# A change to a kernel

A Trainium2 kernel in raw Bass. Each change is traced through the code before it is run; then its result is given, and at the end why.

## The inputs

From the reference program:

~~~python
D_MODEL = 1024
BATCH = 1
SEQ = 256
DEPTH = 2
RMS_EPS = 1e-5
SSD_EXPAND = 2
SSD_INNER = SSD_EXPAND * D_MODEL
SSD_HEAD_DIM = 64
SSD_HEADS = SSD_INNER // SSD_HEAD_DIM
SSD_STATE = 128
SSD_GROUPS = 4
SSD_HPG = SSD_HEADS // SSD_GROUPS
SSD_CONV = 4
SSD_CHUNK = 128
SSD_CONV_CH = SSD_INNER + 2 * SSD_GROUPS * SSD_STATE
ATTN_HEAD_DIM = 128
ATTN_KV_HEADS = D_MODEL // ATTN_HEAD_DIM
ATTN_PATTERNS = ((128, 1), (512, 4), (2048, 16))
ATTN_N_PAT = len(ATTN_PATTERNS)
ATTN_Q_HEADS = ATTN_N_PAT * ATTN_KV_HEADS
ATTN_OUT = ATTN_KV_HEADS * ATTN_HEAD_DIM
ATTN_BLOCK = 128
ROPE_THETA = 500000.0
ROPE_DIM = ATTN_HEAD_DIM // 4
FFN_HIDDEN = -(-8 * D_MODEL // (3 * 256)) * 256
_SEGMENTS = (SSD_INNER, SSD_CONV_CH, SSD_HEADS, ATTN_Q_HEADS * ATTN_HEAD_DIM,
             ATTN_OUT, ATTN_OUT, D_MODEL, D_MODEL)
IN_SPLITS = tuple(int(s) for s in np.cumsum(_SEGMENTS)[:-1])
N_IN = int(sum(_SEGMENTS))
PLE_DIM = 256
MIX_WIDTH = D_MODEL
RET_HEAD_DIM = 128
def setup_inputs(seed=0):
    out = dict(first_inputs(seed))
    for name, value in second_inputs(seed + 1).items():
        if name != "x":
            out[name + "_2"] = value
    return out
def setup_inputs(seed=0):
    import zlib
    import numpy as np
    out = dict(_drawn_inputs(seed))
    spreads = {}
    factors = {'d_skip': 4.931,
     'ssd_norm': 2.779,
     'ret_norm_g_2': 5.82,
     'q_norm_g_2': 8.0,
     'k_norm_g_2': 8.0,
     'ple_norm_g_2': 4.488,
     'rel_bias_2': 6.977}
    for name, (base, spread) in spreads.items():
        noise = np.random.default_rng([zlib.crc32(name.encode()), seed]).standard_normal(out[name].shape)
        drawn = base * np.exp(spread * noise) if base else spread * noise
        out[name] = __import__('jax').numpy.asarray(drawn.astype(out[name].dtype))
    for name, factor in factors.items():
        out[name] = (out[name] * factor).astype(out[name].dtype)
    return out
~~~

## The kernel

This version passes the check below. Parts that the changes do not touch are left out, as marked.

~~~python
from contextlib import ExitStack
import numpy as np
import concourse.bass as bass
from concourse import mybir
F32 = mybir.dt.float32
F32R = mybir.dt.float32r
ALU = mybir.AluOpType
ACT = mybir.ActivationFunctionType
AX = mybir.AxisListType
P = 128
D = 1024
KD = D // P
S = 256
T = S // P
L = 2
INNER, GROUPS, STATE = 2048, 4, 128
HEADS = 32
HPG = HEADS // GROUPS
# ... lines 19 to 23 left out
NEG = -1e30
# ... lines 25 to 29 left out
RING = 3
# ... lines 31 to 43 left out
DOWN_AT = GU_AT + 2 * NGU
SINGLES = 4
DOWN_FULL = (KF - SINGLES) // 2
CHUNKS1 = DOWN_AT + DOWN_FULL + SINGLES
BLOCKS1 = DOWN_AT + KF // 2
assert CHUNKS1 % RING == 0
FULL_AT = DOWN_AT + SINGLES
PAIRED1 = (OUT_AT - 1, GU_AT - 1, CHUNKS1 - 1)
# ... lines 52 to 62 left out
BASE2 = L * CHUNKS1
C_MIX, C_FFN, C_CW, C_CB, C_SN = 0, 8, 16, 112, 136
C_DTB, C_AL, C_DS, C_WDT = 152, 184, 216, 248
N_PAR1 = C_WDT + KD * HEADS
# ... lines 67 to 73 stand in the diff
N_CONST1 = K_HEAD + HEADS
K_ROPE2 = 0
# ... lines 76 to 83 left out
        self.sem, self.base, self.n = sem, 0, 0
    def start(self, base):
        self.base, self.n = base, 0
    def then(self, eng, ins):
        ins.then_inc(self.sem, 1)
        self.n += 1
        eng.wait_ge(self.sem, self.base + self.n)
class Signal:
    def __init__(self, sem, per):
        self.sem, self.per = sem, per
    def at(self, layer, n):
        return layer * self.per + n
def bc(ap, *shape):
    return ap.to_broadcast([P, *shape])
def build(nc, stream, pars, const1, const2, onehot, relb, final_g, ple_g, w_x, out, rev):
    ctx = ExitStack()
    with ctx:
        def sb(name, shape, dt=F32):
            return ctx.enter_context(nc.sbuf_tensor(name, shape, dt))
        def sem(name):
            return ctx.enter_context(nc.semaphore(name))
        W = sb("w_raw", [P, RING, CH])
        WH = sb("w_high", [P, RING, CH], F32R)
        WL = sb("w_low", [P, RING, CH], F32R)
        h = sb("h", [P, T, D])
        uH = sb("u_high", [P, KD, S], F32R)
        uL = sb("u_low", [P, KD, S], F32R)
        b_at = nc.sbuf_base
        bH = sb("b_high", [P, 24, S], F32R)
        bL = sb("b_low", [P, 24, S], F32R)
        con_at = nc.sbuf_base
        con = sb("con", [P, N_CONST1])
        par = sb("par", [P, N_PAR])
# ... lines 117 to 124 stand in the diff
        adt_l = sb("adt_l", [P, T * HEADS], F32R)
        x_at = nc.sbuf_base
        X = sb("scratch", [P, 16384])
        ps = ctx.enter_context(nc.psum_tensor("ps", [P, 8, 512], F32))
# ... lines 129 to 134 stand in the diff
        head_of = con[:, K_HEAD:K_HEAD + HEADS]
        at = [0]
# ... lines 137 to 139 left out
            return X[:, start:start + n]
        def early(name, part, tile, n, dt=F32):
# ... lines 142 to 153 stand in the diff
        Y0 = cut(2048)
        Y = [Y0[:, i * 1024:(i + 1) * 1024].rearrange("p (t n) -> p t n", t=T) for i in range(2)]
        gate_a = Y0.rearrange("p (t n) -> p t n", t=T)
        btok = cut(512).rearrange("p (g n) -> p g n", g=GROUPS)
# ... lines 158 to 162 left out
        sg = Q0[:, 0:1024].rearrange("p (i t n) -> p i t n", i=2, t=T)
        ac = Q0[:, 1024:2048].rearrange("p (i t n) -> p i t n", i=2, t=T)
# ... lines 165 to 172 stand in the diff
        ev = [V0[:, i * 1024:(i + 1) * 1024].rearrange("p (t n) -> p t n", t=T) for i in range(2)]
        ev.append(Y[0])
# ... lines 175 to 181 left out
        cbm = M0.rearrange("p (t g l) -> p t g l", t=T, g=GROUPS)
# ... lines 183 to 185 left out
        at[0] = 0
# ... lines 187 to 191 left out
        kdec_c = con[:, K_KDEC:K_KDEC + 4]
# ... lines 193 to 212 left out
        msc = early("block_scores", 0, 4, 4 * (S + P))
        msc1 = msc[:, 0:4 * S].rearrange("p (h k) -> p h k", h=4)
        msc0 = msc[:, 4 * S:4 * (S + P)].rearrange("p (h k) -> p h k", h=4)
        mpT = early("block_probs_t", 0, 10, 4 * (S + P))
        mpT1 = mpT[:, 0:4 * S].rearrange("p (h k) -> p h k", h=4)
        mpT0 = mpT[:, 4 * S:4 * (S + P)].rearrange("p (h k) -> p h k", h=4)
        sg2 = early("embed_gate", 0, 16, T * D)[:, :].rearrange("p (t n) -> p t n", t=T)
        ple_gain = early("ple_gain", 1, 4, D)[:, :]
        dump = (rt[:, 0, :], rt[:, 1, :], rows2[:, 0, 0:512], rows2[:, 1, 512:1024])
        sq = early("squares", 1, 8, T * D)[:, :].rearrange("p (t n) -> p t n", t=T)
        assert max(used1, at[0]) <= 16384, (used1, at[0])
        sat = [0]
        def tiny(n):
            sat[0] += n
            return small[:, sat[0] - n:sat[0]]
        eps1, eps2 = tiny(1), tiny(1)
        ssum = tiny(T)
        rinv = tiny(T)
        squares4 = tiny(4)
        rinv_in = tiny(T)
        fix, scale2, rinv_g = tiny(T), tiny(T), tiny(T)
        gains = tiny(KD)
        rinv_ff = tiny(T)
        gsum = tiny(T)
        ginv = tiny(T)
        dt = tiny(T * HEADS)
        dtx, dta, dte, dtu, dtd, dtz, dtl = (tiny(T * HEADS) for _ in range(7))
        nega = tiny(HEADS)
        adt = tiny(T * HEADS)
        acum = tiny(3 * HEADS)
        nacum = tiny(T * HEADS)
        spare = tiny(8)
# ... lines 245 to 250 stand in the diff
        azi = tiny(T)
        head_ss = [tiny(T * 4) for _ in range(3)]
        head_mean = tiny(T * 4)
        mmax, mneg, mz = tiny(T * 4), tiny(T * 4), tiny(T * 4)
        ple_ss = tiny(T)
        assert sat[0] <= 1024
        w_loaded = [sem(f"w_loaded{i}") for i in range(RING)]
        high_ready = sem("high_ready")
        split_done = sem("split_done")
        products_done = sem("products_done")
        def signal(name, per):
            return Signal(sem(name), per)
# ... lines 263 to 268 left out
        cumt_ps = signal("cumt_ps", 1)
# ... lines 270 to 272 left out
        xt_ps = signal("xt_ps", GROUPS)
        row_ps = signal("row_ps", 2 * GROUPS)
        state_ps = signal("state_ps", GROUPS)
        yd_ps = signal("yd_ps", 2 * GROUPS)
        off_ps = signal("off_ps", GROUPS)
        yt_ps = signal("yt_ps", 2 * GROUPS)
# ... lines 279 to 300 left out
        cumt_out = signal("cumt_out", 1)
# ... lines 302 to 313 left out
        set_up = sem("set_up")
# ... lines 315 to 332 left out
        xdt_ready = signal("xdt_ready", GROUPS)
        ssd_m = signal("ssd_m", 2 * GROUPS)
        ssd_y = signal("ssd_y", 2 * GROUPS)
        y_scaled = signal("y_scaled", GROUPS)
        y_weighted = signal("y_weighted", 2 * GROUPS)
        conv_done = signal("conv_done", 6)
        y_ready = signal("y_ready", 2 * GROUPS)
        roped = signal("roped", 8)
        att_masked = signal("att_masked", 8)
        att_p = signal("att_p", 8)
        o_ready = signal("o_ready", 8)
# ... lines 344 to 350 stand in the diff
        ret_t_ps = signal("ret_t_ps", 2)
        rev_ps = sem("rev_ps")
# ... lines 353 to 414 left out
        def tok(t):
            return slice(t * P, (t + 1) * P)
        def four(ap):
            return ap.rearrange("p (j n) -> p j n", j=4)
# ... lines 419 to 421 left out
        def _(sp):
# ... lines 423 to 433 left out
            sp.dma_start(con[:, K_MASK:N_CONST1], const1[:, K_MASK:N_CONST1]).then_inc(masks_loaded, 16)
# ... lines 435 to 473 left out
        def _(pe):
# ... lines 475 to 478 left out
            def turn(o, i):
                return nc.tensor.transpose(o, i, ident)
# ... lines 481 to 495 left out
            def ffn_turn(l, q):
# ... lines 497 to 499 left out
                for j in range(4):
                    last = turn(ps[:, 4 + q, tok(j)], h[:, t, tok(4 * i + j)])
                last.then_inc(ffn_cols.sem, 1)
            def before(l, c):
                if c == 0:
                    start_turn(l, 2)
                if c == 2:
# ... lines 507 to 514 left out
                    for t in range(T):
                        last = nc.tensor.matmul(ps[:, 5, tok(t)], rinv_in[:, t:t + 1].to_broadcast([P, P]), ident,
                                                start=True, stop=True)
                    last.then_inc(rinv_ps.sem, 1)
                if c == 3:
                    pe.wait_ge(dtt_out.sem, dtt_out.at(l, 1))
                    pe.wait_ge(rinv_out.sem, rinv_out.at(l, 1))
                    for t in range(T):
                        last = nc.tensor.matmul(ps[:, 5, t * HEADS:(t + 1) * HEADS], dtT[0:HEADS, tok(t)],
                                                ident[0:HEADS, 0:HEADS], start=True, stop=True)
                    last.then_inc(dt_ps.sem, 1)
                if c == 6:
                    pe.wait_ge(ones_ready, 1)
                    pe.wait_ge(adt_ready.sem, adt_ready.at(l, 1))
                    for i, (m, t) in enumerate(((tri_r, 0), (tri_r, 1), (later_r, 0))):
                        o, a = ps[:, 5, i * HEADS:(i + 1) * HEADS], slice(t * HEADS, (t + 1) * HEADS)
                        nc.tensor.matmul(o, m[:, :], adt_h[:, a], start=True, stop=False)
                        last = nc.tensor.matmul(o, m[:, :], adt_l[:, a], start=False, stop=True)
# ... lines 533 to 539 stand in the diff
                    for g in range(GROUPS):
                        last = turn(ps[:, 4, tok(g)], BC[:, g, tok(0)])
                    last.then_inc(btok_ps.sem, 1)
                    for t in range(T):
                        for g in range(GROUPS):
# ... lines 545 to 547 left out
                for g, i in enumerate(XT):
                    if c == 2 * i + 5:
                        pe.wait_ge(conv_act.sem, conv_act.at(l, 3 + g))
                        if g == 0:
                            pe.wait_ge(btok_out.sem, btok_out.at(l, 1))
                            pe.wait_ge(cumt_out.sem, cumt_out.at(l, 1))
                        else:
                            pe.wait_ge(ssd_y.sem, ssd_y.at(l, 2 * g))
                        for t in range(T):
                            for j in range(4):
                                last = turn(ps[:, 4 + t, tok(j)], conv[:, j, tok(t)])
                        last.then_inc(xt_ps.sem, 1)
                    for t, at_c in ((0, 2 * i + 6), (1, 2 * i + 8)):
                        if c == at_c:
                            if t == 1:
                                pe.wait_ge(state_out.sem, state_out.at(l, g + 1))
                            elif g == 0:
                                pe.wait_ge(cb_masked.sem, cb_masked.at(l, 1))
# ... lines 566 to 578 stand in the diff
                        pe.wait_ge(ssd_exp.sem, ssd_exp.at(l, 2 * g + 1))
                        nc.tensor.matmul(ps[:, 6, :], btok[:, g, :], xds, start=True, stop=True).then_inc(state_ps.sem, 1)
                for g, i in enumerate(XT):
                    if c == 2 * i + 13:
                        pe.wait_ge(y_scaled.sem, y_scaled.at(l, g + 1))
                        if g < GROUPS - 1:
                            pe.wait_ge(xdt_ready.sem, xdt_ready.at(l, g + 2))
                        else:
                            pe.wait_ge(ssd_y.sem, ssd_y.at(l, 2 * GROUPS))
                        for t in range(T):
                            for j in range(4):
                                last = turn(ps[:, 4 + t, tok(j)], Y[g % 2][:, t, tok(j)])
                            last.then_inc(yt_ps.sem, 1)
                for g, i in enumerate(XT):
                    for t, at_c in ((0, 2 * i + 9), (1, 2 * i + 10)):
                        if c == at_c:
                            pe.wait_ge(ssd_m.sem, ssd_m.at(l, 2 * g + t + 1))
                            if g:
                                pe.wait_ge(y_weighted.sem, y_weighted.at(l, 2 * g))
                            for e in range(HPG):
                                last = nc.tensor.matmul(ps[:, 4 + t, e * HD:(e + 1) * HD], EM[t][:, e, :],
# ... lines 600 to 621 left out
                for n, s in enumerate(HEAD_AT):
                    hh = n % 4
                    if c == s:
                        pe.wait_ge(qk_out.sem, qk_out.at(l, 4 if n < 4 else 8))
                        if n == 0:
                            pe.wait_ge(y_weighted.sem, y_weighted.at(l, 2 * GROUPS))
# ... lines 628 to 637 left out
                for n, s in enumerate(HEAD_AT):
                    hh = n % 4
                    if c == s + 2:
# ... lines 641 to 645 left out
                        turn(ps[:, 7, tok(2)], sc1[:, tok(1)]).then_inc(pt_ps.sem, 1)
# ... lines 647 to 668 left out
            def by_rows(parts, banks, hi, lo, first, last_k, wait_for, between=None, t0_done=None):
# ... lines 670 to 681 left out
                last.then_inc(products_done, len(parts))
            def by_quarters(parts, banks, hi, lo, last_k, wait_for, quarter_done, turned):
                for q, (t, half) in enumerate(QUARTERS):
                    for slot, ks in parts:
# ... lines 686 to 691 left out
                        if q == 3:
                            last.then_inc(products_done, 1)
# ... lines 694 to 707 left out
            def chunk(l, c):
# ... lines 709 to 712 left out
                pe.wait_ge(split_done, l * CHUNKS1 + c + 1 + RING)
# ... lines 714 to 792 left out
                if c < SSD_AT or GU_AT <= c < DOWN_AT:
                    last.then_inc(products_done, 1)
# ... lines 795 to 898 left out
            def chunk2(l, c):
# ... lines 900 to 905 left out
                pe.wait_ge(split_done, BASE2 + n + 1 + RING)
                if c == PLE_AT:
                    pe.wait_ge(ple_split.sem, ple_split.at(l, 1))
                    for t in range(T):
# ... lines 910 to 915 left out
                        last.then_inc(*((ple_done.sem, 1) if t == 0 else (products_done, 1)))
                elif c < OUT2_AT:
# ... lines 918 to 935 left out
                    last.then_inc(products_done, 1)
# ... lines 937 to 963 left out
        def _(act):
            chain = scalar_chain
            def done(l, c, base=0):
                act.wait_ge(products_done, l * CHUNKS1 + c + 1 + RING)
            def split_high(l, c):
                n = D if DOWN_AT <= c < FULL_AT else CH
                act.wait_ge(w_loaded[c % RING], (l * (CHUNKS1 // RING) + c // RING + 1) * 16)
                act.wait_ge(products_done, l * CHUNKS1 + c + 1)
                nc.scalar.activation(WH[:, c % RING, 0:n], W[:, c % RING, 0:n], ACT.Copy).then_inc(high_ready, 1)
            def squared(q):
                t, i = QUARTERS[q]
                return nc.scalar.activation(rows[:, t, half_of(i)], h[:, t, half_of(i)], ACT.Square,
                                            accum_out=squares4[:, q:q + 1])
# ... lines 977 to 982 stand in the diff
            def ffn_to_high(l, q):
                act.wait_ge(ffn_weighted.sem, ffn_weighted.at(l, q + 1))
                high(q, colsF[:, q, :]).then_inc(ffn_high.sem, 1)
            act.dma_start(con[:, 0:K_MASK], const1[:, 0:K_MASK]).then_inc(late_loaded, 16)
            act.dma_start(par[:, :], pars[0:P, :]).then_inc(par_loaded, 16)
            act.wait_ge(set_up, 1)
            with act.Fori(0, L) as l:
                chain.start(l * SCH1)
                nc.scalar.activation(spare[:, 0:1], spare[:, 1:2], ACT.Copy)
# ... lines 992 to 1008 left out
                nc.scalar.activation(dtT[0:HEADS, :], ps[0:HEADS, 4, 0:S], ACT.Copy).then_inc(dtt_out.sem, 1)
                act.wait_ge(rinv_ps.sem, rinv_ps.at(l, 1))
                nc.scalar.activation(rinv_rows, ps[:, 5, 0:S], ACT.Copy).then_inc(rinv_out.sem, 1)
                for c in range(4, CHUNKS1):
                    split_high(l, c)
                    if c == 6:
# ... lines 1015 to 1017 left out
                        nc.scalar.activation(dte, dta, ACT.Exp, scale=-1.0).then_inc(dt_steps.sem, 1)
# ... lines 1019 to 1021 left out
                    if c == 9:
                        act.wait_ge(cum_out.sem, cum_out.at(l, 1))
                        nc.scalar.activation(dec_in, acum[:, HEADS:2 * HEADS], ACT.Exp)
                        nc.scalar.activation(dec_out, acum[:, 2 * HEADS:3 * HEADS], ACT.Exp).then_inc(decays.sem, 1)
# ... lines 1026 to 1042 left out
                    if c % 2 == 0 and 0 <= c // 2 - 2 < NT1 and TILES1[c // 2 - 2][0] not in "xBC":
# ... lines 1044 to 1053 left out
                        elif name[:2] == "gs":
                            if name == "gs0":
                                act.wait_ge(off_ps.sem, off_ps.at(l, GROUPS))
# ... lines 1057 to 1064 left out
                        else:
                            n = [q[0] for q in QK].index(name)
                            e = QK[n][2]
                            if n in (5, 6):
                                act.wait_ge(y_ready.sem, y_ready.at(l, 2 * GROUPS))
# ... lines 1070 to 1074 left out
                        for t in range(T):
                            ins = nc.scalar.activation(o[:, t, :], ps[:, 2 * (i % 2) + t, :], f, scale=rinv_in[:, t:t + 1])
# ... lines 1077 to 1083 stand in the diff
                    for n, at_c in enumerate(QK_OUT):
                        if c == at_c:
# ... lines 1086 to 1088 left out
                            nc.scalar.activation(o, ps[:, b:b + 2, :].rearrange("p b (j s) -> p (b j) s", j=2), ACT.Copy)\
                                .then_inc(qk_out.sem, 1)
                    for g, i in enumerate(XT):
                        if c == 2 * i + 8:
                            act.wait_ge(state_ps.sem, state_ps.at(l, g + 1))
                            if g:
                                act.wait_ge(off_ps.sem, off_ps.at(l, g))
                            nc.scalar.activation(state, ps[:, 6, :], ACT.Copy).then_inc(state_out.sem, 1)
# ... lines 1097 to 1107 stand in the diff
                            act.wait_ge(y_gated.sem, y_gated.at(l, g + 1))
                            for t in range(T):
                                ins = nc.scalar.activation(E0[:, t * 512:(t + 1) * 512], Y[g % 2][:, t, :], ACT.Square,
                                                           accum_out=gsum[:, t:t + 1])
                            chain.then(act, ins)
                            nc.scalar.activation(gsum, gsum, ACT.Sqrt, bias=eps1, scale=GROUPS / INNER).then_inc(group_root.sem, 1)
                        if c == 2 * i + 15:
                            for t in range(T):
                                act.wait_ge(y_weighted.sem, y_weighted.at(l, 2 * g + t + 1))
                                nc.scalar.activation(bH[:, 4 * g:4 * g + 4, tok(t)], four(ev[0][:, t, :]), ACT.Copy)\
                                    .then_inc(y_high.sem, 1)
                    for n, s in enumerate(HEAD_AT):
                        if c == s + 2:
                            act.wait_ge(att_masked.sem, att_masked.at(l, n + 1))
                            nc.scalar.activation(sc1, sc1, ACT.Exp, bias=anb[:, 1:2], scale=SCALE, accum_out=az[:, 1:2])
                            nc.scalar.activation(sc0, sc0, ACT.Exp, bias=anb[:, 0:1], scale=SCALE, accum_out=az[:, 0:1])\
                                .then_inc(att_exp.sem, 1)
                    for n, s in enumerate(HEAD_AT):
                        if c == s + 4:
# ... lines 1127 to 1129 left out
                            nc.scalar.activation(pT, ps[:, 7, 0:S + P], ACT.Copy).then_inc(pt_out.sem, 1)
                        if c == s + 5:
                            act.wait_ge(o_ps.sem, o_ps.at(l, n + 1))
                            nc.scalar.activation(bH[:, 16 + n, :], ps[:, 6, 0:S], ACT.Copy).then_inc(o_high.sem, 1)
# ... lines 1134 to 1152 left out
                    for j in range(NGU):
# ... lines 1154 to 1163 left out
                        if c == GU_AT + 2 * j + 6:
                            act.wait_ge(act_ps.sem, act_ps.at(l, j + 1))
                            nc.scalar.activation(bH[:, 2 * j:2 * j + 2, :], ps[:, 4 + j % 2, :].rearrange("p (i s) -> p i s", i=2),
                                                 ACT.Copy).then_inc(act_high.sem, 1)
                assert chain.n == SCH1, chain.n
            chain.start(L * SCH1)
            def split2_high(l, c):
                n = l * CHUNKS2 + c
                act.wait_ge(w_loaded[n % RING], ((BASE2 + n) // RING + 1) * 16)
                act.wait_ge(products_done, BASE2 + n + 1)
                nc.scalar.activation(WH[:, n % RING, :], W[:, n % RING, :], ACT.Copy).then_inc(high_ready, 1)
            def done2(l, c):
                act.wait_ge(products_done, l * CHUNKS2 + (BASE2 + c + 1 + RING))
# ... lines 1177 to 1229 left out
            for l in range(L):
# ... lines 1231 to 1247 left out
                for c in range(2, CHUNKS2):
# ... lines 1249 to 1254 left out
                    if c == 18:
                        act.wait_ge(mpt_ps.sem, mpt_ps.at(l, 1))
                        nc.scalar.activation(mpT0, four(ps[:, 5, :]), ACT.Copy)
                        nc.scalar.activation(mpT1, ps[:, 6:8, :].rearrange("p b (j s) -> p (b j) s", j=2), ACT.Copy).then_inc(mpt_out.sem, 1)
                        for t in range(T):
                            act.wait_ge(ret_weighted.sem, ret_weighted.at(l, t + 1))
                            nc.scalar.activation(uH[:, 0:4, tok(t)], four(cols2[:, 2 + t, :]), ACT.Copy).then_inc(merged_high.sem, 1)
# ... lines 1262 to 1294 left out
                    if c == 10:
                        act.wait_ge(kv_ps.sem, kv_ps.at(l, 1))
                        nc.scalar.activation(kvs, four(ps[:, 4, :]), ACT.Copy).then_inc(kv_out.sem, 1)
# ... lines 1298 to 1306 left out
                    if c == 16:
                        act.wait_ge(m_masked.sem, m_masked.at(l, 1))
                        for t, m in ((0, msc0), (1, msc1)):
                            for hh in range(4):
                                a = 4 * t + hh
                                ins = nc.scalar.activation(m[:, hh, :], m[:, hh, :], ACT.Exp, bias=mneg[:, a:a + 1],
                                                           accum_out=mz[:, a:a + 1])
                        ins.then_inc(m_exp.sem, 1)
                    if c == 20:
                        for t in range(T):
                            act.wait_ge(merged_cols.sem, merged_cols.at(L + l, T + t + 1))
                            nc.scalar.activation(uH[:, 4:8, tok(t)], four(ps[:, 4 + t, :]), ACT.Copy).then_inc(merged_high.sem, 1)
# ... lines 1319 to 1338 left out
            for q in range(4):
                gate_sigmoid(L - 1, q)
# ... lines 1341 to 1361 stand in the diff
            with pool.Fori(0, L) as l:
                pool.wait_ge(rotated.sem, rotated.at(l, 1))
                nc.gpsimd.tensor_tensor(out=by_head(kdec), in0=by_head(ev2[0][:, 0, :]), in1=bc(kdec_c.unsqueeze(2), 4, P),
# ... lines 1365 to 1368 left out
        def _(dve):
            chain = vector_chain
            def tt(o, a, b, op):
                return nc.vector.tensor_tensor(out=o, in0=a, in1=b, op=op)
            def split_low(l, c):
                n = D if DOWN_AT <= c < FULL_AT else CH
                dve.wait_ge(high_ready, l * CHUNKS1 + c + 1)
                tt(WL[:, c % RING, 0:n], W[:, c % RING, 0:n], WH[:, c % RING, 0:n].bitcast(F32), ALU.subtract).then_inc(split_done, 1)
# ... lines 1377 to 1379 left out
            def start_add(l, q):
# ... lines 1381 to 1384 left out
                else:
                    dve.wait_ge(products_done, l * CHUNKS1 + RING)
                nc.vector.scalar_tensor_tensor(out=h[:, t, half_of(i)], in0=quarter(q, (6, 7, 2, 3)), scalar=rinv_ff[:, t:t + 1],
                                               in1=h[:, t, half_of(i)], op0=ALU.mult, op1=ALU.add).then_inc(start_h.sem, 1)
            def weighted(q, src, col):
                i = QUARTERS[q][1]
                return tt(four(colsF[:, q, :]), four(src), bc(par[:, col + 4 * i:col + 4 * i + 4].unsqueeze(2), 4, P), ALU.mult)
            def low(q, src):
                t, i = QUARTERS[q]
                u = uH[:, 4 * i:4 * i + 4, tok(t)].bitcast(F32)
                return tt(uL[:, 4 * i:4 * i + 4, tok(t)], four(src), u, ALU.subtract)
# ... lines 1396 to 1401 left out
            def merge(l, q):
# ... lines 1403 to 1405 left out
                else:
                    dve.wait_ge(products_done, l * CHUNKS1 + OUT_AT + RING)
# ... lines 1408 to 1412 left out
            def ffn_add(l, q):
# ... lines 1414 to 1416 left out
                else:
                    dve.wait_ge(products_done, l * CHUNKS1 + GU_AT + RING)
# ... lines 1419 to 1425 left out
            def convolve(l, n, part):
# ... lines 1427 to 1429 left out
                if part == 0:
                    dve.wait_ge(products_done, l * CHUNKS1 + 2 * i + 2 + RING)
# ... lines 1432 to 1436 left out
                    tt(xpad[:, :, TAPS - 1:TAPS - 1 + S], ps[:, b:b + 2, :].rearrange("p b (j s) -> p (b j) s", j=2),
                       bc(rinv_rows.unsqueeze(1), 4, S), ALU.mult).then_inc(xbc_out.sem, 1)
# ... lines 1439 to 1449 left out
                    ins.then_inc(conv_done.sem, 1)
            nc.vector.memset(eps2, EPS2).then_inc(split_done, RING)
            nc.vector.memset(eps1, EPS1).then_inc(products_done, RING)
            nc.vector.memset(rinv_ff, 0.0)
            nc.vector.memset(spare, 0.0)
            nc.vector.memset(mneg, 0.0).then_inc(set_up, 1)
            nc.vector.memset(ps[:, 2:4, :], 0.0)
            nc.vector.memset(ps[:, 6:8, :], 0.0).then_inc(down_done.sem, 3)
            dve.wait_ge(down_done.sem, 3)
            with dve.Fori(0, L) as l:
# ... lines 1460 to 1478 left out
                tt(dtw_l[:, :], par[:, C_WDT:C_WDT + KD * HEADS], dtw_h[:, :].bitcast(F32), ALU.subtract).then_inc(dtw_ready.sem, 1)
# ... lines 1480 to 1484 left out
                def two(a):
                    return a.rearrange("p (t n) -> p t n", t=T)
                for c in range(4, CHUNKS1):
                    for g, i in enumerate(XT):
# ... lines 1489 to 1492 left out
                        if c == 2 * i + 12:
# ... lines 1494 to 1497 left out
                            chain.then(dve, tt(yoff.rearrange("p (e d) -> p e d", e=HPG), ps[:, 7, :].rearrange("p (e d) -> p e d", e=HPG),
                                               bc(dec_in[:, g * HPG:(g + 1) * HPG].unsqueeze(2), HPG, HD), ALU.mult))
                            tt(y[:, 1, :], y[:, 1, :], yoff, ALU.add).then_inc(ssd_y.sem, 1)
                    split_low(l, c)
                    if c == 5:
                        dve.wait_ge(dt_ps.sem, dt_ps.at(l, 1))
                        for t in range(T):
                            ins = nc.vector.scalar_tensor_tensor(out=two(dtx)[:, t, :], in0=ps[:, 5, t * HEADS:(t + 1) * HEADS],
# ... lines 1506 to 1517 left out
                    if c == 7:
# ... lines 1519 to 1523 left out
                        chain.then(dve, nc.vector.scalar_tensor_tensor(out=two(adt), in0=two(dt), scalar=-1.0,
                                                                       in1=bc(nega.unsqueeze(1), T, HEADS), op0=ALU.mult, op1=ALU.mult))
                        chain.then(dve, nc.vector.tensor_copy(adt_h[:, :], adt))
                        tt(adt_l[:, :], adt, adt_h[:, :].bitcast(F32), ALU.subtract).then_inc(adt_ready.sem, 1)
                    if c == 9:
# ... lines 1529 to 1536 stand in the diff
                        for t in range(T):
                            ins = tt(cbm[:, t], four(ps[:, 6 + t, :]), bc(tri_r[:, :].bitcast(F32).unsqueeze(1), GROUPS, P), ALU.mult)
# ... lines 1539 to 1541 left out
                    for g, i in enumerate(XT):
                        hs = slice(g * HPG, (g + 1) * HPG)
                        y = Y[g % 2]
                        def heads(a):
                            return a.rearrange("p (e d) -> p e d", e=HPG)
                        if c == 2 * i + 7:
# ... lines 1548 to 1550 left out
                            for t in range(T):
                                tt(heads(y[:, t, :]), heads(ps[:, 4 + t, :]),
                                   bc(par[:, C_DS + g * HPG:C_DS + (g + 1) * HPG].unsqueeze(2), HPG, HD), ALU.mult)
                                ins = tt(heads(xdt[:, t, :]), heads(ps[:, 4 + t, :]),
                                         bc(dt[:, t * HEADS + g * HPG:t * HEADS + (g + 1) * HPG].unsqueeze(2), HPG, HD), ALU.mult)
# ... lines 1556 to 1558 left out
                            tt(heads(xds), heads(ps[:, 4, :]), bc(dt_out[:, g * HPG:(g + 1) * HPG].unsqueeze(2), HPG, HD), ALU.mult)\
                                .then_inc(xds_ready.sem, 1)
# ... lines 1561 to 1567 stand in the diff
                            tt(y, y, ev[0], ALU.mult).then_inc(y_gated.sem, 1)
                        if c == 2 * i + 13:
# ... lines 1570 to 1574 left out
                        if c == 2 * i + 15:
                            for t in range(T):
                                dve.wait_ge(yt_ps.sem, yt_ps.at(l, 2 * g + t + 1))
                                tt(four(ev[0][:, t, :]), four(ps[:, 4 + t, :]),
                                   bc(par[:, C_SN + 4 * g:C_SN + 4 * g + 4].unsqueeze(2), 4, P), ALU.mult).then_inc(y_weighted.sem, 1)
                            for t in range(T):
                                dve.wait_ge(y_high.sem, y_high.at(l, 2 * g + t + 1))
                                tt(bL[:, 4 * g:4 * g + 4, tok(t)], four(ev[0][:, t, :]), bH[:, 4 * g:4 * g + 4, tok(t)].bitcast(F32),
                                   ALU.subtract).then_inc(y_ready.sem, 1)
# ... lines 1584 to 1586 left out
                    for n, (name, i, e, _) in enumerate(QK):
                        if c == 2 * i + 5:
# ... lines 1589 to 1591 left out
                            for t in range(T):
                                xx = for_h[:, t]
                                tt(rope_a[:, t], xx[:, :, 0:32], bc(rope_c[:, t, :].unsqueeze(1), 4, 32), ALU.mult)
                                tt(rope_b[:, t, :, 0:half], xx[:, :, half:32], bc(rope_s[:, t, 0:half].unsqueeze(1), 4, half), ALU.mult)
                                ins = tt(rope_b[:, t, :, half:32], xx[:, :, 0:half], bc(rope_s[:, t, half:32].unsqueeze(1), 4, half), ALU.mult)
# ... lines 1597 to 1610 left out
                    for n, s in enumerate(HEAD_AT):
                        if c == s + 2:
                            dve.wait_ge(set_up, 1)
# ... lines 1614 to 1623 left out
                        if c == s + 5:
                            dve.wait_ge(o_high.sem, o_high.at(l, n + 1))
                            tt(bL[:, 16 + n, :], ps[:, 6, 0:S], bH[:, 16 + n, :].bitcast(F32), ALU.subtract).then_inc(o_ready.sem, 1)
                    if c == ATT_AT + 1:
                        for t in range(T):
                            if t == 0:
                                dve.wait_ge(t0_done.sem, t0_done.at(l, 1))
                            else:
                                dve.wait_ge(products_done, l * CHUNKS1 + ATT_AT + RING)
# ... lines 1633 to 1663 left out
                    for j in range(NGU):
# ... lines 1665 to 1670 left out
                        if c == GU_AT + 2 * j + 6:
                            dve.wait_ge(act_high.sem, act_high.at(l, j + 1))
                            tt(bL[:, 2 * j:2 * j + 2, :], ps[:, 4 + j % 2, :].rearrange("p (i s) -> p i s", i=2),
                               bH[:, 2 * j:2 * j + 2, :].bitcast(F32), ALU.subtract).then_inc(act_ready.sem, 1)
# ... lines 1675 to 1680 left out
            def split2_low(l, c):
                n = l * CHUNKS2 + c
                dve.wait_ge(high_ready, BASE2 + n + 1)
                tt(WL[:, n % RING, :], W[:, n % RING, :], WH[:, n % RING, :].bitcast(F32), ALU.subtract).then_inc(split_done, 1)
# ... lines 1685 to 1703 left out
            def out2_add(l, q):
# ... lines 1705 to 1707 left out
                else:
                    dve.wait_ge(products_done, l * CHUNKS2 + (BASE2 + GATE_AT + RING))
# ... lines 1710 to 1723 left out
            for l in range(L):
# ... lines 1725 to 1740 left out
                for c in range(2, CHUNKS2):
                    if c == 16:
                        dve.wait_ge(bias_loaded, 16)
                        dve.wait_ge(set_up, 1)
# ... lines 1745 to 1791 left out
                    if c == 3:
                        pt = par[:, C_PT:C_PT + 2 * S].rearrange("p (k s) -> p k s", k=2)
                        chain.then(dve, nc.vector.tensor_copy(bH[:, 0:2, :], pt))
                        tt(bL[:, 0:2, :], pt, bH[:, 0:2, :].bitcast(F32), ALU.subtract).then_inc(ple_split.sem, 1)
# ... lines 1796 to 1839 left out
                    if c == 15:
# ... lines 1841 to 1843 left out
                        tt(heads8(rt), heads8(ps[:, 4:6, :]), bc(by_head(head_mean).unsqueeze(3), T, 4, P), ALU.add).then_inc(centred.sem, 1)
# ... lines 1845 to 1847 left out
                    if c == 20:
                        for t in range(T):
                            dve.wait_ge(merged_high.sem, merged_high.at(L + l, T + t + 1))
                            tt(uL[:, 4:8, tok(t)], four(ps[:, 4 + t, :]), uH[:, 4:8, tok(t)].bitcast(F32), ALU.subtract)\
# ... lines 1852 to 1876 left out
def constants():
    i = np.arange(P)
    c1 = np.zeros((P, N_CONST1), np.float32)
# ... lines 1880 to 1885 stand in the diff
        ok = (dist >= 0) & (dist % dil == 0) & (dist // dil <= window // dil)
        c1[:, K_MASK + g * S:K_MASK + (g + 1) * S] = np.where(ok, 0.0, NEG)
# ... lines 1888 to 1895 left out
    c1[:, K_ROPE1:K_KDEC] = np.concatenate(table(500000.0, 32), 1)
# ... lines 1897 to 1900 left out
    for k in range(4):
        c2[:, K_DECAY + k * P:K_DECAY + (k + 1) * P] = np.where(rel >= 0, np.exp(log_g[k] * np.maximum(rel, 0)) * SCALE, 0)
        c2[:, K_QPOW + k * P:K_QPOW + (k + 1) * P] = np.exp(log_g[k] * (i + 1.0))[None, :]
        c1[:, K_KDEC + k] = np.exp(log_g[k] * (P - 1 - i)) * SCALE
# ... lines 1905 to 1910 left out
    for j in range(REV):
        onehot[bucket[S - 1 - j] if j < S else BUCKETS, j] = 1.0 if j < S else NEG
    return c1, c2, onehot
# ... lines 1914 to 1923 left out
def lay_out(a):
# ... lines 1925 to 1956 left out
    c1, c2, onehot = constants()
# ... lines 1958 to 1977 left out
~~~

## The check

Each version is built for the chip and then run in the instruction-level simulator with its race detector on. The run must end, and the outputs must be finite and agree with the reference within bounds. A version can fail by a data race, a semaphore race, a deadlock, NaN or inf, wrong values, a read of memory that it has not written, or a refusal by the build. The simulator fills memory that was never written with NaN and refuses most reads of bytes that still belong to an earlier tile.

## Change 1, to the kernel above

~~~diff
--- before.py
+++ after.py
@@ -67,7 +67,7 @@
 C_NG, C_YW, C_QN, C_KN, C_FG, C_PT = 0, 8, 16, 17, 18, 26
 N_PAR2 = C_PT + 2 * S
 N_PAR = max(N_PAR1, N_PAR2)
-K_ID, K_TRI, K_LATER, K_MASK = 0, 128, 256, 384
+K_TRI, K_LATER, K_STEPS, K_ID, K_MASK = 0, 128, 256, 384, 520
 K_ROPE1 = K_MASK + NPAT * S
 K_KDEC = K_ROPE1 + 2 * T * 32
 K_HEAD = K_KDEC + 4
@@ -117,8 +117,7 @@
         small = sb("small", [P, 1024])
         tri_r = nc.alloc_sbuf_tensor_at("tri_r", [P, P], F32R, offset=con_at + K_TRI * 4)
         later_r = nc.alloc_sbuf_tensor_at("later_r", [P, P], F32R, offset=con_at + K_LATER * 4)
-        ident_r = sb("ident_r", [P, P], F32R)
-        never_r = sb("never_r", [P, P], F32R)
+        steps_r = nc.alloc_sbuf_tensor_at("steps_r", [P, P], F32R, offset=con_at + K_STEPS * 4)
         dtw_h = sb("dtw_h", [P, KD * HEADS], F32R)
         dtw_l = sb("dtw_l", [P, KD * HEADS], F32R)
         adt_h = sb("adt_h", [P, T * HEADS], F32R)
@@ -129,6 +128,7 @@
         ident = con[:, K_ID:K_ID + P]
         tri = con[:, K_TRI:K_TRI + P]
         later = con[:, K_LATER:K_LATER + P]
+        steps = con[:, K_STEPS:K_STEPS + P]
         mask = con[:, K_MASK:K_MASK + NPAT * S].rearrange("p (g k) -> p g k", g=NPAT)
         rope_c = con[:, K_ROPE1:K_ROPE1 + T * 32].rearrange("p (t j) -> p t j", t=T)
         rope_s = con[:, K_ROPE1 + T * 32:K_ROPE1 + 2 * T * 32].rearrange("p (t j) -> p t j", t=T)
@@ -142,12 +142,12 @@
             at_byte = b_at + (part * 24 + tile) * S * 4
             return nc.alloc_sbuf_tensor_at(name, [P, n], dt, offset=at_byte)
         xpad = early("xpad", 0, 8, 4 * (S + TAPS))[:, :].rearrange("p (j s) -> p j s", j=4)
-        rinv_rows = early("rinv_rows", 1, 8, S)[:, :]
+        rinv_rows = early("rinv_rows", 0, 13, S)[:, :]
         xdt = early("xdt", 0, 16, T * 512)[:, :].rearrange("p (t n) -> p t n", t=T)
         conv = early("conv", 0, 20, 4 * S)[:, :].rearrange("p (j s) -> p j s", j=4)
         EM = [early(f"ssd_decay{i}", 1, 16 + 4 * i, HPG * P)[:, :].rearrange("p (e l) -> p e l", e=HPG)
               for i in range(2)]
-        DR = early("decay_rows", 1, 12, HPG * P, F32R)
+        DR = [early(f"decay_rows{t}", 1, 8 + 4 * t, HPG * P, F32R) for t in range(T)]
         BC0 = cut(2048)
         BC = BC0.rearrange("p (j s) -> p j s", j=8)
         gate_s = BC0.rearrange("p (t n) -> p t n", t=T)
@@ -165,8 +165,8 @@
         E_AT = at[0]
         E0 = cut(1536)
         dtT = E0[:, 1024:1280]
-        cumT = E0[:, 1024:1024 + P]
-        cum_hl = nc.alloc_sbuf_tensor_at("cum_high_low", [P, T, 2 * HEADS], F32R, offset=x_at + (E_AT + 1280) * 4)
+        cumT = nc.alloc_sbuf_tensor_at("cum_rows", [P, P], F32R, offset=x_at + (E_AT + 1024) * 4)
+        cum_hl = nc.alloc_sbuf_tensor_at("cum_high_low", [P, T, GROUPS, 2, HPG], F32R, offset=x_at + (E_AT + 1280) * 4)
         sc1, sc0 = E0[:, 0:768], E0[:, 768:1152]
         pT = E0[:, 1152:1536]
         V0 = cut(2048)
@@ -245,6 +245,7 @@
         dec_in = tiny(HEADS)
         dec_out = tiny(HEADS)
         dt_out = tiny(HEADS)
+        never = tiny(1)
         amax = tiny(T)
         anb = tiny(T)
         az = tiny(T)
@@ -344,7 +345,8 @@
         ssd_gated = signal("ssd_gated", T)
         act_ready = signal("act_ready", NGU)
         act_rows = signal("act_rows", NGU)
-        decay_rows = signal("decay_rows", GROUPS)
+        rows_masked = signal("rows_masked", 1)
+        rows_loaded = [signal(f"rows_loaded{t}", 16 * GROUPS) for t in range(T)]
         xds_ready = signal("xds_ready", GROUPS)
         y_gated = signal("y_gated", GROUPS)
         ple_done = signal("ple_done", 1)
@@ -533,7 +535,7 @@
                     last.then_inc(cum_ps.sem, 1)
                 if c == 8:
                     pe.wait_ge(cum_out.sem, cum_out.at(l, 1))
-                    turn(ps[:, 5, 0:P], cum_hl[:, :, :].rearrange("p t n -> p (t n)").bitcast(F32)).then_inc(cumt_ps.sem, 1)
+                    turn(ps[:, 5, 0:P], cum_hl[:, :, :, :, :].rearrange("p t g k e -> p (t g k e)").bitcast(F32)).then_inc(cumt_ps.sem, 1)
                 if c == 8:
                     pe.wait_ge(conv_act.sem, conv_act.at(l, 2))
                     pe.wait_ge(dt_given.sem, dt_given.at(l, 1))
@@ -566,13 +568,10 @@
                             else:
                                 pe.wait_ge(ssd_y.sem, ssd_y.at(l, 2 * g))
                                 pe.wait_ge(qk_out.sem, qk_out.at(l, g))
-                            pe.wait_ge(decay_rows.sem, decay_rows.at(l, g + 1))
-                            one_col = (tri_r, later_r)[t][:, P // 2 - 1:P // 2].to_broadcast([P, P])
+                            pe.wait_ge(rows_loaded[t].sem, rows_loaded[t].at(l, 16 * (g + 1)))
                             for b in range(2):
-                                nc.tensor.matmul(four(ps[:, 6 + b, :]), ident_r[:, :], bc(never_r[:, :].unsqueeze(1), 4, P),
-                                                 start=True, stop=False)
-                                last = nc.tensor.matmul(ps[:, 6 + b, :], one_col, DR[:, b * 512:(b + 1) * 512],
-                                                        start=False, stop=True)
+                                last = nc.tensor.matmul(ps[:, 6 + b, :], steps_r[:, :], DR[t][:, b * 512:(b + 1) * 512],
+                                                        start=True, stop=True)
                             last.then_inc(row_ps.sem, 1)
                     if c == 2 * i + 7:
                         pe.wait_ge(xds_ready.sem, xds_ready.at(l, g + 1))
@@ -977,6 +976,9 @@
             def high(q, src):
                 t, i = QUARTERS[q]
                 return nc.scalar.activation(uH[:, 4 * i:4 * i + 4, tok(t)], four(src), ACT.Copy)
+            def load_rows(g, t):
+                n = t * 2 * HEADS + g * 2 * HPG
+                act.dma_start(DR[t][0:2, :].bitcast(F32), cumT[n:n + 2 * HPG, :].bitcast(F32)).then_inc(rows_loaded[t].sem, 16)
             def start_to_high(l, q):
                 act.wait_ge(start_weighted.sem, start_weighted.at(l, q + 1))
                 high(q, colsF[:, q, :]).then_inc(start_high.sem, 1)
@@ -1077,7 +1079,11 @@
                         ins.then_inc(tile_out.sem, 1)
                     if c == 10:
                         act.wait_ge(cumt_ps.sem, cumt_ps.at(l, 1))
-                        nc.scalar.activation(cumT, ps[:, 5, 0:P], ACT.Copy).then_inc(cumt_out.sem, 1)
+                        nc.scalar.activation(cumT[:, :], ps[:, 5, 0:P], ACT.Copy).then_inc(cumt_out.sem, 1)
+                        act.wait_ge(rows_masked.sem, rows_masked.at(l, 1))
+                        act.wait_ge(cumt_out.sem, cumt_out.at(l, 1))
+                        load_rows(0, 0)
+                        load_rows(0, 1)
                     if c == 10:
                         act.wait_ge(btok_ps.sem, btok_ps.at(l, 1))
                         nc.scalar.activation(btok, four(ps[:, 4, :]), ACT.Copy).then_inc(btok_out.sem, 1)
@@ -1097,11 +1103,13 @@
                         for t, at_c in ((0, 2 * i + 7), (1, 2 * i + 9)):
                             if c == at_c:
                                 act.wait_ge(row_ps.sem, row_ps.at(l, 2 * g + t + 1))
+                                if g < GROUPS - 1:
+                                    load_rows(g + 1, t)
                                 if g:
                                     act.wait_ge(yd_ps.sem, yd_ps.at(l, 2 * (g - 1) + t + 1))
                                 for e in range(HPG):
                                     a = t * HEADS + g * HPG + e
-                                    ins = nc.scalar.activation(EM[t][:, e, :], ps[:, 6 + e // 4, tok(e % 4)], ACT.Exp,
+                                    ins = nc.scalar.activation(EM[t][:, e, 1:P], four(ps[:, 6 + e // 4, :])[:, e % 4, 1:P], ACT.Exp,
                                                                bias=nacum[:, a:a + 1])
                                 ins.then_inc(ssd_exp.sem, 1)
                         if c == 2 * i + 13:
@@ -1341,21 +1349,18 @@
         @block.gpsimd
         def _(pool):
             pool.wait_ge(late_loaded, 16)
-            nc.gpsimd.tensor_copy(ident_r[:, :], ident)
-            nc.gpsimd.tensor_scalar(never_r[:, :], later, NEG, None, ALU.mult)
+            nc.gpsimd.tensor_copy(steps_r[:, :], steps)
+            nc.gpsimd.memset(never, NEG)
             nc.gpsimd.tensor_copy(tri_r[:, :], tri)
             nc.gpsimd.tensor_copy(later_r[:, :], later).then_inc(ones_ready, 1)
             pool.wait_ge(masks_loaded, 16)
             with pool.Fori(0, L) as l:
-                def rows_of(g):
-                    pool.wait_ge(cumt_out.sem, cumt_out.at(l, 1))
-                    if g:
-                        pool.wait_ge(row_ps.sem, row_ps.at(l, 2 * g))
-                    nc.gpsimd.tensor_tensor(out=DR[:, :].rearrange("p (e l) -> p e l", e=HPG), in0=bc(cumT.unsqueeze(1), HPG, P),
-                                            in1=bc(head_of[:, g * HPG:(g + 1) * HPG].unsqueeze(2), HPG, P),
-                                            op=ALU.mult).then_inc(decay_rows.sem, 1)
-                for g in range(GROUPS):
-                    rows_of(g)
+                pool.wait_ge(products_done, l * CHUNKS1 + RING)
+                for t in range(T):
+                    ins = nc.gpsimd.tensor_tensor(out=DR[t][:, :].rearrange("p (e l) -> p e l", e=HPG),
+                                                  in0=bc(con[:, K_ID + 1:K_ID + 1 + P].unsqueeze(1), HPG, P),
+                                                  in1=bc(never.unsqueeze(2), HPG, P), op=ALU.mult)
+                ins.then_inc(rows_masked.sem, 1)
             def by_head(a):
                 return a.rearrange("p (h n) -> p h n", h=4)
             pool.wait_ge(tables_loaded, 16)
@@ -1529,8 +1534,9 @@
                         dve.wait_ge(cum_ps.sem, cum_ps.at(l, 1))
                         nc.vector.tensor_scalar(nacum, ps[:, 5, 0:T * HEADS], -1.0, None, ALU.mult)
                         nc.vector.tensor_copy(acum, ps[:, 5, 0:3 * HEADS])
-                        chain.then(dve, nc.vector.tensor_copy(cum_hl[:, :, 0:HEADS], two(ps[:, 5, 0:T * HEADS])))
-                        tt(cum_hl[:, :, HEADS:2 * HEADS], two(ps[:, 5, 0:T * HEADS]), cum_hl[:, :, 0:HEADS].bitcast(F32), ALU.subtract)\
+                        cums = ps[:, 5, 0:T * HEADS].rearrange("p (t g e) -> p t g e", t=T, g=GROUPS)
+                        chain.then(dve, nc.vector.tensor_copy(cum_hl[:, :, :, 0, :], cums))
+                        tt(cum_hl[:, :, :, 1, :], cums, cum_hl[:, :, :, 0, :].bitcast(F32), ALU.subtract)\
                             .then_inc(cum_out.sem, 1)
                     if c == 10:
                         dve.wait_ge(cb_ps.sem, cb_ps.at(l, 1))
@@ -1561,7 +1567,9 @@
                         for t, at_c in ((0, 2 * i + 8), (1, 2 * i + 10)):
                             if c == at_c:
                                 dve.wait_ge(ssd_exp.sem, ssd_exp.at(l, 2 * g + t + 1))
-                                tt(EM[t], EM[t], bc(cbm[:, t, g, :].unsqueeze(1), HPG, P), ALU.mult).then_inc(ssd_m.sem, 1)
+                                nc.vector.tensor_copy(EM[t][:, :, 0:1], bc(cbm[:, t, g, 0:1].unsqueeze(1), HPG, 1))
+                                tt(EM[t][:, :, 1:P], EM[t][:, :, 1:P], bc(cbm[:, t, g, 1:P].unsqueeze(1), HPG, P - 1), ALU.mult)\
+                                    .then_inc(ssd_m.sem, 1)
                         if c == 2 * i + 12:
                             dve.wait_ge(ssd_y.sem, ssd_y.at(l, 2 * g + 2))
                             dve.wait_ge(tile_out.sem, tile_out.at(l, ACT_TILE[ZT[g]]))
@@ -1880,6 +1888,7 @@
     c1[:, K_ID:K_ID + P] = np.eye(P)
     c1[:, K_TRI:K_TRI + P] = i[:, None] <= i[None, :]
     c1[:, K_LATER:K_LATER + P] = i[:, None] > i[None, :]
+    c1[:, K_STEPS:K_STEPS + P] = (i[:, None] <= i[None, :]) | (i[:, None] == 1)
     c1[:, K_HEAD:K_HEAD + HEADS] = i[:, None] % HEADS == np.arange(HEADS)[None, :]
     dist = (P + i)[:, None] - np.arange(S)[None, :]
     for g, (window, dil) in enumerate(PATTERNS):
~~~

### Trace

1. Hunks in order.
- Constants: K_TRI 0, K_LATER 128, K_STEPS 256, K_ID 384, K_MASK 520.
- Tensors: `ident_r`, `never_r` removed; `steps_r` aliases `con`; a `steps` view is added.
- `rinv_rows` moves from part 1 tile 8 to part 0 tile 13; `DR` becomes two tensors at part 1 tiles 8 and 12.
- `cumT` becomes an F32R tensor; `cum_hl` becomes [P,2,4,2,8].
- `never = tiny(1)` is added.
- Semaphores: `decay_rows` removed; `rows_masked` and `rows_loaded[0..1]` added.
- PE: the transpose view changes, and one matmul per bank (6, 7) replaces two.
- ACT: DMAs by `load_rows`; the exponent skips column 0.
- Pool: writes `steps_r`, `never` and the masked rows.
- DVE: regrouped `cum_hl` and a separate column 0 of `EM`.
- Host: `c1` gains `K_STEPS`.

2. Does the new matmul give the old row? `steps[k,m]` is 1 for k<=m or k==1, so rows 0 and 1 reach every m. `DR[t]` row 0 holds the high parts and row 1 the low ones. Row k>=2 holds NEG where the identity column l+1 equals k. Output (m,l) is high + low, plus NEG when 2 <= l+1 <= m. For l=5 that masks m>=6; for l=126, m=127; for l=127 nothing. Only l=0 stays unmasked, since its NEG sat in row 1, which the DMA overwrites. ACT skips that column and DVE copies `cbm[:, t, g, 0:1]` there. `cbm` was multiplied by `tri`, so only s=0 survives, with factor exp(0)=1. The arithmetic agrees.

3. Is the shifted identity slice initialised? `con[:, K_ID + 1:K_ID + 1 + P]` is columns 385..512. Column 512 is zero from `np.zeros`, and ACT's DMA of `con[:, 0:K_MASK]` covers 0..519. `pool.wait_ge(late_loaded, 16)` precedes the read. Constants grow by 136 words while 256 words of `ident_r`/`never_r` go, so space shrinks.

4. Row order through the transpose. `cum_hl` flattens to t*64 + g*16 + k*8 + e. `n = t * 2 * HEADS + g * 2 * HPG` gives 0 at (g=0,t=0), 32 at (2,0), 112 at (3,1); the last slice is 112:128. Source [16,128] in flat order fills [2,1024]: eight high rows form row 0, eight low rows form row 1. Both sides hold 2048 words. The shapes differ; the Trainium skill's page on DMA picks the engine count from each side's own slowest dimension (here 2 and 16, so k=2), so the sides are not bound to one shape. How the builder splits them is not shown. `bitcast(F32)` on both sides avoids a cast on an HWDGE queue, and the values were already rounded by F32R writers.

5. Semaphore values. `rows_loaded[t]` has 64 per layer. For l=0, g=0 PE waits 16; g=2, 48; g=3, 64; for l=1, g=0, 80. Can two DMAs share a semaphore in flight? `load_rows(g + 1, t)` follows ACT's wait on `row_ps` 2g+t+1, and that matmul itself waited for the full previous count, so one DMA per semaphore is open. The same wait closes the overwrite of `DR[t]` rows 0:2 against PE's read.

6. First loads. ACT at c==10 waits `rows_masked.at(l, 1)` and its own `cumt_out`, then issues both. Pool's mask write waits `products_done` at l*CHUNKS1+RING: 3 at l=0, from DVE's memset; at l=1, every product of layer 0, so PE has finished with bL tiles 8..15. `rows_masked` sits on the second Pool instruction; each core finishes its share of the first before the second, so completion covers both. ACT needs only PE's c==8 transpose and Pool, so no cycle appears with PE's wait at 2i+6.

7. Does bL overwrite `DR` too early? DVE writes bL tiles 8..11 for g=2 at 2*XT[2]+15, after `yt_ps` from PE's 2*XT[2]+13. `DR[0]` is last read at 2*XT[3]+6. XT is not printed. The printed waits bound its spacing: PE's xt turn for g at 2i+5 waits `ssd_y` of g-1, which needs the yd matmul at 2i+10 of g-1, so the spacing is at least 3. The yt turn of g-1 waits `xdt_ready` of g, whose transposes are at 2i+5, so it is at most 4. At 4 the yt turn would overwrite bank 4 ahead of PE's wait on `xds_ready`, though `xds` reads that bank; 3 fits. At 3, the read at 2*XT[2]+12 precedes the yt turn on PE. `DR[1]`, tiles 12..15, is first overwritten by g=3, later still.

8. `rinv_rows` at part 0 tile 13: `xpad` starts at tile 8 and ends just past the start of tile 12 if TAPS is 4; `xdt` starts at 16. bH tiles 12..15 are written for g=3 after `y_weighted`, which follows the convolutions on DVE. At l=1, ACT's write waits for `rinv_ps`, which PE issues after the previous layer's down matmuls; matmuls complete in order. No overlap in time.

9. `cumT` life. It holds words 1024..1151 of E0. The square at 2i+13 writes 0..1023. `sc0` (768:1152) belongs to attention, after PE's wait for all `y_weighted`, hence after every `rows_loaded`. The last DMA read is thus ordered.

10. `EM`. DVE's column-0 copy follows its wait on `ssd_exp`, and ACT had waited on `yd_ps` of the previous group, so PE's reading is over. `ssd_m` is on the following instruction of the same FIFO engine, so PE sees both. The ranges 0:1 and 1:P are disjoint. Three free dimensions in the `cum_hl` subtract, with one PSUM input, are legal; `chain.then` orders copy before subtract.

11. `never`: Pool writes it by memset and reads it in `tensor_tensor`; nothing waits on a Pool semaphore between. Is that an unordered read? `products_done >= 3` comes from DVE and proves nothing about Pool. The Trainium skill's GPSIMD page says core k serves the same 16 partitions of each instruction and starts the next when its share is finished; the hazard named there is partitions written by a different core. Here each partition's word is written and read by one core, with two copies between. On that account it is ordered, yet a detector that demands a semaphore for every same-engine dependency would object. This kernel's DVE and ACT code carries such waits.

12. `steps_r` reaches PE under `ones_ready`, incremented by the last Pool copy; PE waits on it at c==6, before the first row matmul.

13. Weighing. No certain fault is found. The riskiest access is `in1=bc(never.unsqueeze(2), HPG, P)`, closed only by per-core order on Pool, followed by the reshaping DMA, whose flat order is right. `DR[0]`, the riskiest reuse, is held by the `yt_ps` wait. If the version fails, a reported race on `never` comes first in likelihood, then a refusal of the DMA. The forecast is a pass, moderately held.

Verdict before the run: it passes the check (chance of passing: 60 in 100).

### Result

The version failed with a data race.

~~~text
RaceCondition: Single-core race (core 0)
READ(small) without proper synchronization with prior op WRITE(small) which is Pool instruction #6, but this READ is only synchronized with Pool instructions through #4.
Prior Instruction I-7457 :  PL Memset out=[dt.float32@small_set+904:[[1024, 128], [1, 1]]] mode=Const constant=4048155338 
Current Instruction I-7471 :  PL TensorTensor wait:S[products_done]>=R[Pool_tmp_7468] out=[dt.float32r@decay_rows0_58_set:[[1024, 128], [1, 1024]]] in=[dt.float32@con_set+385:[[1452, 128], [0, 8], [1, 128]], dt.float32@small_set+904:[[1024, 128], [0, 8], [0, 128]]] op=AluOpType.mult 
~~~

## Trying a fix

Step 11 named this race. Pool's memset of `never` is instruction #6, writing `small_set+904`; constant 4048155338 is the bit pattern of -1e30. The `tensor_tensor` reading that word waits only on `products_done`, which covers Pool through #4. Waiting on the later copy's `ones_ready` supplies the missing completion.

~~~diff
--- before.py
+++ after.py
@@ -1354,4 +1354,5 @@
             nc.gpsimd.tensor_copy(tri_r[:, :], tri)
             nc.gpsimd.tensor_copy(later_r[:, :], later).then_inc(ones_ready, 1)
+            pool.wait_ge(ones_ready, 1)
             pool.wait_ge(masks_loaded, 16)
             with pool.Fori(0, L) as l:
~~~

The copy that raises `ones_ready` follows the memset, and PE already relies on that signal for the earlier copy into `tri_r`. Pool's wait needs only Pool's own earlier work, so it adds no cycle, and it changes no count or allocation. The run stopped early, so the reshaping DMA, the `DR` reuse and the numerical result remain untested; these carry the remaining risk. Chance of passing: 80 in 100.

The patched version passed the check.

The run confirms that Pool's wait on `ones_ready` closes the reported race and that nothing behind it fails the check; the patched version was not run on a chip. It cures the fault and keeps the whole change. The wait also takes in the copies to `tri_r` and `later_r`. The try's "which covers Pool through #4" says more of `products_done` than the message does, which does not name the wait that gives this cover: in layer 0 DVE's `memset(eps1, EPS1)` meets that wait, with no wait on Pool before it in the printed lines.

## Why change 1 failed

The deciding rule is the checker's: as its message shows, program order on Pool alone does not order a read after an earlier Pool write; between them Pool needs a wait on an increment that covers the write, or an explicit drain. Before the change Pool, in the printed lines, read back nothing that it had written: `never_r` went to PE, which waits on `ones_ready`, and `rows_of` read `cumT` behind `cumt_out`.

Harm on a chip is not settled. Both operands start at partition 0, so one core writes and reads each word, and the stale read measured on the GPSIMD page concerns a different core.

The trace in hindsight. Step 11 had the right pair and the right fact, "`products_done >= 3` comes from DVE and proves nothing about Pool". It then closed the suspicion with "On that account it is ordered". That used a warning about different cores as a guarantee for one core, although the same page says that completion gates only what waits on the instruction's semaphore.

The same step noted that the DVE and ACT code carries waits for such reads. `chain.then(dve, nc.vector.tensor_copy(adt_h[:, :], adt))`, before the subtract that reads `adt_h`, shows that convention, while Pool had no wait on its own work before this read.

Step 13 should therefore have forecast a failure by a data race. It ranked this race first in likelihood yet still forecast a pass. Its second candidate, a refusal of the reshaping DMA, did not occur: the patched version leaves `load_rows` unchanged. The reuse of `DR[0]` and `rinv_rows` in steps 7 and 8 is also unchanged there and passed the simulator.

To carry over. When a change makes one Pool instruction read SBUF that an earlier Pool instruction wrote, look for an increment on the writer or on a later Pool compute instruction that Pool itself waits on before the read, or for an explicit drain of Pool between the two. A wait met by another engine's increment that does not itself follow the write, as DVE's did not here, or copies in between, does not supply it for this checker.
